# Moving ten taps of one channel group of the 31-tap depthwise convolution from the Vector engine to GpSimd in the GLU loop

A Trainium2 kernel in raw Bass, reviewed for correctness before it was run.

## The reference

~~~python
import jax, jax.numpy as jnp
from jax import lax
import numpy as np
import math
D_MODEL = 2048
BATCH = 1
SEQ = 256
DEPTH = 1
CHUNK = 64
PLE_DIM = 256
DN_HEADS = 16
DN_HEAD_DIM = 128
DN_WIDTH = DN_HEADS * DN_HEAD_DIM
SHORT_CONV = 4
CONV_CH = D_MODEL
CONV_KERNEL = 31
N_BRANCHES = 2
EPS = 1e-6
IN_SIZES = (3 * DN_WIDTH,
            DN_WIDTH,
            DN_HEADS,
            DN_HEADS,
            2 * CONV_CH,
            CONV_CH,
            N_BRANCHES * D_MODEL)
IN_COLS = sum(IN_SIZES)
def _split_points():
    return np.cumsum(np.array(IN_SIZES))[:-1].tolist()
def rmsnorm(x, g):
    xf = x.astype(jnp.float32)
    y = xf * lax.rsqrt(jnp.mean(xf * xf, axis=-1, keepdims=True) + EPS)
    return (y * g.astype(jnp.float32)).astype(x.dtype)
def layernorm(x, g, b):
    xf = x.astype(jnp.float32)
    mu = jnp.mean(xf, axis=-1, keepdims=True)
    var = jnp.mean(jnp.square(xf - mu), axis=-1, keepdims=True)
    y = (xf - mu) * lax.rsqrt(var + EPS)
    return (y * g.astype(jnp.float32) + b.astype(jnp.float32)).astype(x.dtype)
def l2norm(x):
    return x * lax.rsqrt(jnp.sum(x * x, axis=-1, keepdims=True) + EPS)
def causal_depthwise_conv(x, w):
    K = w.shape[0]
    xp = jnp.pad(x, ((0, 0), (K - 1, 0), (0, 0)))
    return lax.conv_general_dilated(
        xp, w[:, None, :].astype(x.dtype), window_strides=(1,), padding='VALID',
        dimension_numbers=('NWC', 'WIO', 'NWC'), feature_group_count=x.shape[-1])
def gated_delta_chunked(q, k, v, g, beta):
    B, S, H, Dk = q.shape
    nc = S // CHUNK
    def to_chunks(t):
        t = t.reshape((B, nc, CHUNK, H) + t.shape[3:])
        return jnp.moveaxis(t, 3, 1)
    q, k, v = to_chunks(q) * (Dk ** -0.5), to_chunks(k), to_chunks(v)
    g, beta = to_chunks(g), to_chunks(beta)
    gc = jnp.cumsum(g, axis=-1)
    idx = jnp.arange(CHUNK)
    causal = idx[:, None] >= idx[None, :]
    strict = idx[:, None] > idx[None, :]
    decay = jnp.exp(jnp.where(causal, gc[..., :, None] - gc[..., None, :], -jnp.inf))
    kb = k * beta[..., None]
    A = jnp.einsum('bhnid,bhnjd->bhnij', kb, k) * decay * strict
    eye = jnp.eye(CHUNK, dtype=jnp.float32)
    T = lax.linalg.triangular_solve(eye + A, jnp.broadcast_to(eye, A.shape),
                                    left_side=True, lower=True, unit_diagonal=True)
    u = jnp.einsum('bhnij,bhnjd->bhnid', T, v * beta[..., None])
    w = jnp.einsum('bhnij,bhnjd->bhnid', T, kb * jnp.exp(gc)[..., None])
    qk = jnp.einsum('bhnid,bhnjd->bhnij', q, k) * decay
    q_dec = q * jnp.exp(gc)[..., None]
    g_last = gc[..., -1]
    k_end = k * jnp.exp(g_last[..., None] - gc)[..., None]
    xs = tuple(jnp.moveaxis(t, 2, 0) for t in (u, w, qk, q_dec, k_end, g_last))
    def step(Sst, inp):
        u_n, w_n, qk_n, qd_n, ke_n, gl_n = inp
        v_new = u_n - jnp.einsum('bhid,bhde->bhie', w_n, Sst)
        o = jnp.einsum('bhid,bhde->bhie', qd_n, Sst) + jnp.einsum('bhij,bhje->bhie', qk_n, v_new)
        Sst = Sst * jnp.exp(gl_n)[..., None, None] + jnp.einsum('bhid,bhie->bhde', ke_n, v_new)
        return Sst, o
    S0 = jnp.zeros((B, H, Dk, v.shape[-1]), jnp.float32)
    _, o = lax.scan(step, S0, xs)
    return jnp.transpose(o, (1, 0, 3, 2, 4)).reshape(B, S, H, v.shape[-1])
def first_inputs(seed: int = 0) -> dict:
    key = jax.random.key(seed)
    ks = jax.random.split(key, 24)
    f32 = jnp.float32
    nrm = lambda k, shape, s: jax.random.normal(k, shape, f32) * s
    gain = lambda k, shape: 1.0 + 0.05 * jax.random.normal(k, shape, f32)
    dt = jnp.exp(jax.random.uniform(ks[7], (DEPTH, DN_HEADS), f32, np.log(1e-3), np.log(1e-1)))
    return {
        "x": nrm(ks[0], (BATCH, SEQ, D_MODEL), 1.0),
        "p": nrm(ks[1], (DEPTH, BATCH, SEQ, PLE_DIM), 1.0),
        "g_pre": gain(ks[2], (DEPTH, D_MODEL)),
        "w_in": nrm(ks[3], (DEPTH, D_MODEL, IN_COLS), D_MODEL ** -0.5),
        "b_gate": nrm(ks[4], (DEPTH, N_BRANCHES * D_MODEL), 0.02),
        "w_conv_qkv": nrm(ks[5], (DEPTH, SHORT_CONV, 3 * DN_WIDTH), SHORT_CONV ** -0.5),
        "a_log": jnp.log(jax.random.uniform(ks[6], (DEPTH, DN_HEADS), f32, 1.0, 16.0)),
        "dt_bias": dt + jnp.log(-jnp.expm1(-dt)),
        "g_dn_out": gain(ks[8], (DEPTH, DN_HEAD_DIM)),
        "w_dw": nrm(ks[9], (DEPTH, CONV_KERNEL, CONV_CH), CONV_KERNEL ** -0.5),
        "b_dw": nrm(ks[10], (DEPTH, CONV_CH), 0.02),
        "ln_g": gain(ks[11], (DEPTH, CONV_CH)),
        "ln_b": nrm(ks[12], (DEPTH, CONV_CH), 0.02),
        "w_br_a": nrm(ks[13], (DEPTH, DN_WIDTH, D_MODEL), DN_WIDTH ** -0.5),
        "w_br_b": nrm(ks[14], (DEPTH, CONV_CH, D_MODEL), CONV_CH ** -0.5),
        "w_out": nrm(ks[15], (DEPTH, D_MODEL, D_MODEL), D_MODEL ** -0.5),
        "g_post": gain(ks[16], (DEPTH, D_MODEL)),
        "w_ple_gate": nrm(ks[17], (DEPTH, D_MODEL, D_MODEL), D_MODEL ** -0.5),
        "w_ple_proj": nrm(ks[18], (DEPTH, PLE_DIM, D_MODEL), PLE_DIM ** -0.5),
        "g_ple": gain(ks[19], (DEPTH, D_MODEL)),
    }
def first_block(x, p, g_pre, w_in, b_gate, w_conv_qkv, a_log, dt_bias, g_dn_out, w_dw, b_dw,
              ln_g, ln_b, w_br_a, w_br_b, w_out, g_post, w_ple_gate, w_ple_proj, g_ple):
    B, S, _ = x.shape
    f32 = jnp.float32
    for i in range(DEPTH):
        h = rmsnorm(x, g_pre[i])
        proj = h @ w_in[i]
        qkv, z_a, b_raw, a_raw, glu_in, z_b, gate_logits = jnp.split(proj, _split_points(), axis=-1)
        qkv = jax.nn.silu(causal_depthwise_conv(qkv, w_conv_qkv[i]))
        q, k, v = jnp.split(qkv, 3, axis=-1)
        heads = lambda t: t.reshape(B, S, DN_HEADS, DN_HEAD_DIM).astype(f32)
        q, k, v = l2norm(heads(q)), l2norm(heads(k)), heads(v)
        beta = jax.nn.sigmoid(b_raw.astype(f32))
        g_log = -jnp.exp(a_log[i].astype(f32)) * jax.nn.softplus(a_raw.astype(f32) + dt_bias[i].astype(f32))
        o_a = gated_delta_chunked(q, k, v, g_log, beta)
        o_a = rmsnorm(o_a, g_dn_out[i]).reshape(B, S, DN_WIDTH).astype(x.dtype) * jax.nn.silu(z_a)
        y_a = o_a @ w_br_a[i]
        u = jax.nn.glu(glu_in, axis=-1)
        u = causal_depthwise_conv(u, w_dw[i]) + b_dw[i]
        u = jax.nn.silu(layernorm(u, ln_g[i], ln_b[i])) * jax.nn.silu(z_b)
        y_b = u @ w_br_b[i]
        gate_a, gate_b = jnp.split(jax.nn.sigmoid(gate_logits + b_gate[i]), N_BRANCHES, axis=-1)
        mixed = (gate_a * y_a + gate_b * y_b) @ w_out[i]
        x = x + rmsnorm(mixed, g_post[i])
        e = p[i] @ w_ple_proj[i]
        x = x + rmsnorm(jax.nn.sigmoid(x @ w_ple_gate[i]) * e, g_ple[i])
    return x
N_HEADS = 16
QK_NOPE_DIM = 128
ROPE_DIM = 64
V_HEAD_DIM = 128
Q_LORA_RANK = 512
KV_LORA_RANK = 512
MLA_WIDTH = N_HEADS * V_HEAD_DIM
CONV_WIDTH = D_MODEL
CONV_K = 3
ROPE_THETA = 10000.0
RMS_EPS = 1e-6
BLOCK_Q = 128
IN_SPLIT = [
    Q_LORA_RANK,
    KV_LORA_RANK,
    ROPE_DIM,
    MLA_WIDTH,
    CONV_WIDTH,
    CONV_WIDTH,
    CONV_WIDTH,
    CONV_WIDTH,
    D_MODEL,
    D_MODEL,
]
IN_TOTAL = sum(IN_SPLIT)
def _rmsnorm(x, g):
    xf = x.astype(jnp.float32)
    r = lax.rsqrt(jnp.mean(xf * xf, axis=-1, keepdims=True) + RMS_EPS)
    return (xf * r * g.astype(jnp.float32)).astype(x.dtype)
def _rope_tables(positions):
    inv_freq = ROPE_THETA ** (-jnp.arange(0, ROPE_DIM, 2, dtype=jnp.float32) / ROPE_DIM)
    ang = positions.astype(jnp.float32)[..., None] * inv_freq
    return jnp.cos(ang), jnp.sin(ang)
def _apply_rope(x, cos, sin):
    xf = x.astype(jnp.float32)
    x1, x2 = jnp.split(xf, 2, axis=-1)
    out = jnp.concatenate([x1 * cos - x2 * sin, x1 * sin + x2 * cos], axis=-1)
    return out.astype(x.dtype)
def _causal_mla_attention(q_nope, q_rope, k_nope, k_rope, v):
    b, s, h, _ = q_nope.shape
    nb = s // BLOCK_Q
    scale = 1.0 / math.sqrt(QK_NOPE_DIM + ROPE_DIM)
    qn_blocks = q_nope.reshape(b, nb, BLOCK_Q, h, QK_NOPE_DIM).transpose(1, 0, 2, 3, 4)
    qr_blocks = q_rope.reshape(b, nb, BLOCK_Q, h, ROPE_DIM).transpose(1, 0, 2, 3, 4)
    key_pos = jnp.arange(s, dtype=jnp.int32)
    def one_block(args):
        qn, qr, blk = args
        sc = (jnp.einsum('bqhd,bkhd->bhqk', qn, k_nope)
              + jnp.einsum('bqhr,bkr->bhqk', qr, k_rope)).astype(jnp.float32) * scale
        q_pos = blk * BLOCK_Q + jnp.arange(BLOCK_Q, dtype=jnp.int32)
        mask = key_pos[None, :] <= q_pos[:, None]
        sc = jnp.where(mask[None, None], sc, -jnp.inf)
        p = jax.nn.softmax(sc, axis=-1).astype(v.dtype)
        return jnp.einsum('bhqk,bkhd->bqhd', p, v)
    out = lax.map(one_block, (qn_blocks, qr_blocks, jnp.arange(nb, dtype=jnp.int32)))
    return out.transpose(1, 0, 2, 3, 4).reshape(b, s, h, V_HEAD_DIM)
def second_inputs(seed: int = 0) -> dict:
    key = jax.random.key(seed)
    ks = jax.random.split(key, 16)
    f32 = jnp.float32
    def w(k, shape, fan_in):
        return jax.random.normal(k, shape, f32) * (fan_in ** -0.5)
    def gain(k, n):
        return 1.0 + 0.02 * jax.random.normal(k, (n,), f32)
    x = jax.random.normal(ks[0], (BATCH, SEQ, D_MODEL), f32)
    start = jax.random.randint(ks[1], (BATCH, 1), 0, 1024, dtype=jnp.int32)
    positions = start + jnp.arange(SEQ, dtype=jnp.int32)[None, :]
    return {
        "x": x,
        "positions": positions,
        "pre_norm_g": gain(ks[2], D_MODEL),
        "w_in": w(ks[3], (D_MODEL, IN_TOTAL), D_MODEL),
        "q_a_norm_g": gain(ks[4], Q_LORA_RANK),
        "w_q_b": w(ks[5], (Q_LORA_RANK, N_HEADS * (QK_NOPE_DIM + ROPE_DIM)), Q_LORA_RANK),
        "kv_a_norm_g": gain(ks[6], KV_LORA_RANK),
        "w_kv_b": w(ks[7], (KV_LORA_RANK, N_HEADS * (QK_NOPE_DIM + V_HEAD_DIM)), KV_LORA_RANK),
        "conv_w": w(ks[8], (CONV_K, CONV_WIDTH), CONV_K),
        "w_o_mla": w(ks[9], (MLA_WIDTH, D_MODEL), MLA_WIDTH),
        "w_o_conv": w(ks[10], (CONV_WIDTH, D_MODEL), CONV_WIDTH),
        "w_out": w(ks[11], (D_MODEL, D_MODEL), D_MODEL),
        "post_norm_g": gain(ks[12], D_MODEL),
    }
def second_block(x, positions, pre_norm_g, w_in, q_a_norm_g, w_q_b, kv_a_norm_g, w_kv_b,
              conv_w, w_o_mla, w_o_conv, w_out, post_norm_g):
    b, s, _ = x.shape
    cos, sin = _rope_tables(positions)
    for _layer in range(DEPTH):
        h = _rmsnorm(x, pre_norm_g)
        proj = jnp.einsum('bsd,de->bse', h, w_in)
        cuts = [int(c) for c in np.cumsum(IN_SPLIT)[:-1]]
        (q_a, c_kv, k_rope, z_mla, c_in, b_gate, c_gate, z_conv,
         g_mla, g_conv) = jnp.split(proj, cuts, axis=-1)
        q = jnp.einsum('bsr,re->bse', _rmsnorm(q_a, q_a_norm_g), w_q_b)
        q = q.reshape(b, s, N_HEADS, QK_NOPE_DIM + ROPE_DIM)
        q_nope, q_rope = q[..., :QK_NOPE_DIM], q[..., QK_NOPE_DIM:]
        kv = jnp.einsum('bsr,re->bse', _rmsnorm(c_kv, kv_a_norm_g), w_kv_b)
        kv = kv.reshape(b, s, N_HEADS, QK_NOPE_DIM + V_HEAD_DIM)
        k_nope, v = kv[..., :QK_NOPE_DIM], kv[..., QK_NOPE_DIM:]
        q_rope = _apply_rope(q_rope, cos[:, :, None, :], sin[:, :, None, :])
        k_rope = _apply_rope(k_rope, cos, sin)
        attn = _causal_mla_attention(q_nope, q_rope, k_nope, k_rope, v)
        attn = attn.reshape(b, s, MLA_WIDTH) * jax.nn.silu(z_mla)
        y_mla = jnp.einsum('bse,ed->bsd', attn, w_o_mla)
        u = c_gate * c_in
        u_pad = jnp.pad(u, ((0, 0), (CONV_K - 1, 0), (0, 0)))
        conv = sum(conv_w[k] * u_pad[:, k:k + s] for k in range(CONV_K))
        y_conv = jnp.einsum('bse,ed->bsd', b_gate * conv * jax.nn.silu(z_conv), w_o_conv)
        merged = jax.nn.sigmoid(g_mla) * y_mla + jax.nn.sigmoid(g_conv) * y_conv
        out = jnp.einsum('bsd,de->bse', merged, w_out)
        x = x + _rmsnorm(out, post_norm_g)
    return x
def setup_inputs(seed=0):
    out = dict(first_inputs(seed))
    for name, value in second_inputs(seed + 1).items():
        if name != "x":
            out[name + "_2"] = value
    return out
def reference(
    x, p, g_pre, w_in, b_gate, w_conv_qkv, a_log, dt_bias, g_dn_out, w_dw, b_dw, ln_g, ln_b,
    w_br_a, w_br_b, w_out, g_post, w_ple_gate, w_ple_proj, g_ple, positions_2, pre_norm_g_2,
    w_in_2, q_a_norm_g_2, w_q_b_2, kv_a_norm_g_2, w_kv_b_2, conv_w_2, w_o_mla_2, w_o_conv_2,
    w_out_2, post_norm_g_2,
):
    x = first_block(
        x, p, g_pre, w_in, b_gate, w_conv_qkv, a_log, dt_bias, g_dn_out, w_dw, b_dw, ln_g, ln_b,
        w_br_a, w_br_b, w_out, g_post, w_ple_gate, w_ple_proj, g_ple,
    )
    return second_block(
        x, positions_2, pre_norm_g_2, w_in_2, q_a_norm_g_2, w_q_b_2, kv_a_norm_g_2, w_kv_b_2,
        conv_w_2, w_o_mla_2, w_o_conv_2, w_out_2, post_norm_g_2,
    )
_drawn_inputs = setup_inputs
def setup_inputs(seed=0):
    import zlib
    import numpy as np
    out = dict(_drawn_inputs(seed))
    spreads = {}
    factors = {'b_gate': 8.0,
     'b_dw': 2.892,
     'ln_b': 6.536,
     'pre_norm_g_2': 2.822,
     'q_a_norm_g_2': 8.0,
     'kv_a_norm_g_2': 8.0,
     'post_norm_g_2': 5.432}
    for name, (base, spread) in spreads.items():
        noise = np.random.default_rng([zlib.crc32(name.encode()), seed]).standard_normal(out[name].shape)
        drawn = base * np.exp(spread * noise) if base else spread * noise
        out[name] = __import__('jax').numpy.asarray(drawn.astype(out[name].dtype))
    for name, factor in factors.items():
        out[name] = (out[name] * factor).astype(out[name].dtype)
    return out
~~~

## The kernel before

This version passed the check below.

Parts that the change does not touch are left out, as marked.

~~~python
from contextlib import ExitStack
import concourse.bass as bass
from concourse import mybir
ALU = mybir.AluOpType
ACT = mybir.ActivationFunctionType
AX = mybir.AxisListType
F32 = mybir.dt.float32
F32R = mybir.dt.float32r
I32 = mybir.dt.int32
P = 128
TOK = 256
TT = TOK // P
D = 2048
KT = D // P
NB = 512
NJ = D // NB
CT = NB // P
CHUNK_KT = 4
CHUNK = CHUNK_KT * NB
HALF = CHUNK // 2
RAW = 4
HL = 4
LEAD = 3
LO_CREDIT = 2 * RAW
EPS = 1e-6
ROW_BYTES = 512
OWN_BYTES = 49 * 1024
HEADS, DK = 16, 128
SEQ_CHUNK = 64
GH = 4
TURNS = [h for m in range(GH // 2) for h in (m, m + GH // 2)]
TAPS = 31
LEVELS = 5
NCH = TOK // SEQ_CHUNK
SCAN = 2 * (NCH - 1)
CHUNK_ROWS = [slice(c * SEQ_CHUNK, (c + 1) * SEQ_CHUNK) for c in range(TOK // 2 // SEQ_CHUNK)]
EARLY, LATE = slice(0, SEQ_CHUNK // 2), slice(SEQ_CHUNK // 2, SEQ_CHUNK)
BLK = SEQ_CHUNK // 2
BLOCKS = [slice(b * BLK, (b + 1) * BLK) for b in range(P // BLK)]
TURN = 32
TURN_LANDED = 16 * (P // TURN)
TURNS_YA = NJ
TURNS_FC = TURNS_YA + NJ - 1
TURNS_YC = TURNS_FC + 2 * NJ
MTR_YA, MTR_ATTN, MTR_Y = 0, 1, 1 + NJ
PRAW_LANDED = 3 * 16 * (P // TURN)
SHORT = 4
PLE = 256
C_QKV = 0
C_Z = 3 * D
C_BA = C_Z + D
C_GLU = C_BA + 2 * HEADS
C_ZB = C_GLU + 2 * D
C_GATE = C_ZB + D
LORA = 512
NOPE, ROPE, VD = 128, 64, 128
QH = NOPE + ROPE
KVH = NOPE + VD
TAPS2 = 3
SCORES = 3 * P
C2_QA = 0
C2_KV = LORA
C2_KR = 2 * LORA
C2_ZM = C2_KR + ROPE
C2_CIN = C2_ZM + D
C2_BG = C2_CIN + D
C2_CG = C2_BG + D
C2_ZC = C2_CG + D
C2_GM = C2_ZC + D
C2_GC = C2_GM + D
ROPE_THETA = 10000.0
TWO_PI = 6.283185307179586
TWO_PI_1, TWO_PI_2, TWO_PI_3 = 6.28125, 0.001934051513671875, 1.255665914356996e-06
PI_BELOW = 3.1415925
ATT_SCALE = (NOPE + ROPE) ** -0.5
R_DW, R_BDW, R_LNG, R_LNB, R_GPRE, R_GPRE2, R_CW2, R_SC = 0, 31, 32, 33, 34, 35, 36, 40
N_ROWS = R_SC + 3 * SHORT
# ... lines 78 to 80 left out
OP_M, OP_ATTN, OP_Y = 0, NJ, 2 * NJ
ROWS_X = TT
ROWS_PLE = ROWS_X + TT * NJ
TANH_ZB, TANH_Z, TANH_PLE, TANH_ZC, TANH_ZM = 0, NJ, 2 * NJ, 3 * NJ, 4 * NJ
ONCE_TAPS, ONCE_RDIAG, ONCE_P_LO, ONCE_KR, ONCE_KR_SCALED, ONCE_KRT = range(1, 7)
# ... lines 86 to 89 left out
MASK_IDENT, MASK_TRI, MASK_LVL, MASK_CAUSAL = range(1, 5)
PREP_GPRE, PREP_NARROW, PREP_BA, PREP_PC, PREP_GLOG, PREP_KEND, PREP_ANGLE = range(1, 8)
TABLE_SOFTPLUS, TABLE_EXP, TABLE_KEND, TABLE_SIN = range(1, 5)
TR_GAINS, TR_NARROW, TR_ROWS = range(1, 4)
SMALL_DECAYS, SMALL_SUM, SMALL_MEAN, SMALL_RSTD, SMALL_P = range(1, 6)
ROW_SLOT = P // KT
SLOT_GAINS, SLOT_SC = R_LNG // ROW_SLOT, R_SC // ROW_SLOT
N_GAINS = R_CW2 + 3 - R_LNG
SLOTS = SLOT_SC + 2
AT_ROWS2 = N_ROWS % ROW_SLOT * KT
R2_QA, R2_KV, R2_DN, N_ROWS2 = 0, 4, 8, 9
OWN = ((8, 0, 12, (12, 15), 15, 16), (16, 0, 20, (20, 22), 23, 24), (24, 0, 31, (27, 29), 30, 31))
OWN_FIRST = ((8, 9, 10, (11, 15), 16, 19), (16, 20, 21, (22, 24), 25, 27), (24, 25, 26, (27, 29), 30, 31))
OWN_BANKS_FIRST = (2, 0, 0)
V_CONV = (4, 8)
LN_MEAN = 29
LN_NORM = (5, 6, 7, 8)
LN_VALUE = (6, 6, 7, 8, 9, 10, 11, 12, 14, 14, 15, 17, 19, 20, 22, 23)
LN_SILU, LN_GATE, LN_HI, LN_LO = (9, 13, 18, 24), (10, 14, 19, 26), (11, 15, 20, 27), (12, 17, 21, 28)
PARTS = 64 / D
# ... lines 110 to 154 left out
class Chain:
    def __init__(self, eng, sem):
        self.eng, self.sem, self.n = eng, sem, 0
    def inc(self, ins):
        ins.then_inc(self.sem, 1)
        self.n += 1
    def wait(self, lag=0):
        if self.n > lag:
            self.eng.wait_ge(self.sem, self.n - lag)
    def link(self, ins):
        self.inc(ins)
        self.wait()
    def step(self):
        self.eng.sem_inc(self.sem, 1)
        self.n += 1
        self.wait()
    def restart(self):
        if self.n:
# ... lines 173 to 175 left out
def build_layer(nc, t, out):
    PH, HALVES = plan()
    ctx = ExitStack()
    sems = {}
    def sem(name):
        if name not in sems:
            sems[name] = ctx.enter_context(nc.semaphore(name))
        return sems[name]
    def sb(name, shape, dt=F32, stack=ctx):
        return stack.enter_context(nc.sbuf_tensor(name, shape, dt))
    def dram(name, shape, dt=F32):
        return nc.dram_tensor(name, shape, dt, kind="Internal").ap()
# ... lines 188 to 202 left out
    turn_dram = dram("turn_spill", (TOK, NB))
    p_dram = dram("softmax_spill", (P, GH * SCORES))
    x2_dram = dram("residual_spill", (TOK, D))
    with ctx:
        ident = sb("ident", [P, P])
        tri_incl = sb("tri_incl", [P, P])
        strict_lo = sb("strict_lo", [P, P])
        same = sb("same", [P, P])
        half_ones = sb("half_ones", [P, 2, P])
        lvl = sb("lvl", [P, LEVELS - 1, BLK])
        ident_b = sb("ident_b", [P, BLK])
        own_half = sb("own_half", [P, 2])
        m1u = sb("m1u", [P, SEQ_CHUNK])
        tri_c, ident_c = sb("tri_c", [P, SEQ_CHUNK]), sb("ident_c", [P, SEQ_CHUNK])
        ones_mean = sb("ones_mean", [P, P])
        pc = sb("pc", [P, KT, N_ROWS])
        pc2 = sb("pc2", [P, N_ROWS2])
        lnh = sb("lnh", [P, KT, 2])
        neg_half = sb("neg_half", [P, 1])
        beta = sb("beta", [P, TT, HEADS])
        qbeta = sb("qbeta", [P, TT, HEADS])
        glog = sb("glog", [P, TT, HEADS])
        egc = sb("egc", [P, TT, HEADS])
        egcT = sb("egcT", [P, TT * HEADS])
        kend = sb("kend", [P, TT, HEADS])
        egl = sb("egl", [P, TT, 2, HEADS])
        cos_t, sin_t = sb("cos_t", [P, TT, ROPE // 2]), sb("sin_t", [P, TT, ROPE // 2])
        stat = sb("stat", [P, 64])
        def to_row(name):
            gap = -nc.sbuf_base % ROW_BYTES
            if gap:
                sb(name, [P, gap // 4])
        to_row("pad_small")
        raw = sb("raw", [P, RAW, CHUNK])
        w_hi = sb("w_hi", [P, HL, HALF], F32R)
        w_lo = sb("w_lo", [P, HL, HALF], F32R)
        r1h, r1l = sb("r1h", [P, KT, TOK], F32R), sb("r1l", [P, KT, TOK], F32R)
        arena_at = nc.sbuf_base
        assert arena_at % ROW_BYTES == 0 and OWN_BYTES % ROW_BYTES == 0
        with ExitStack() as st:
            s1 = lambda n, shape, dt=F32: sb(n, shape, dt, st)
            upad = s1("upad", [P, CT, TAPS - 1 + TOK])
            ycur = s1("ycur", [P, CT, TOK])
            sg = s1("sg", [P, TT, NB])
            u = s1("u", [P, TT, NB])
            gtA, gtB = s1("gtA", [P, TT, NB]), s1("gtB", [P, TT, NB])
            bgt = s1("bgt", [P, 2, NB])
            th0 = s1("th0", [P, TT, NB])
            sz0 = s1("sz0", [P, TT, NB])
            narrow_t = sz0[:, 0, 0:TOK]
            lvl_wide = th0[:].rearrange("p t n -> p (t n)")[:, 0:(LEVELS - 1) * P].rearrange("p (l n) -> p l n", l=LEVELS - 1)
            m1u_wide = th0[:].rearrange("p t n -> p (t n)")[:, (LEVELS - 1) * P:LEVELS * P]
            pcw = s1("pcw", [P, CT, TAPS + 1])
            bat = s1("bat", [P, TT, 2 * HEADS])
            ba_tmp = s1("ba_tmp", [P, 6, TT, HEADS])
            ba_const = s1("ba_const", [P, 2, HEADS])
            rope_f = s1("rope_f", [P, 6, TT, ROPE // 2])
            pos_i = s1("pos_i", [P, TT], I32)
            pos_f = s1("pos_f", [P, TT])
            inv_f = s1("inv_f", [P, ROPE // 2])
            own_end = delta_at = arena_at + OWN_BYTES
            s1("pad_to_delta", [P, (own_end - nc.sbuf_base) // 4])
            with ExitStack() as st2:
                xt = sb("xt", [P, TT, D], F32, st2)
                crow = sb("crow", [P, SLOTS, P], F32, st2)
            y = s1("y", [P, KT, TOK])
            szT = s1("szT", [P, KT, TOK])
            lnsq = s1("lnsq", [P, CT, TOK])
            lnt = s1("lnt", [P, CT, TOK])
            luh, lul = s1("luh", [P, CT, TOK], F32R), s1("lul", [P, CT, TOK], F32R)
            var = s1("var", [P, TT])
            rows = s1("rows", [P, TOK])
            rdiag = s1("rdiag", [P, TT, P])
        with ExitStack() as st:
            s1 = lambda n, shape, dt=F32: sb(n, shape, dt, st)
            praw = s1("praw", [P, TT, NB])
            cpad = s1("cpad", [P, GH, SHORT - 1 + TOK])
            cy = s1("cy", [P, GH, TOK])
            cth = s1("cth", [P, TT, NB])
            kT, us = s1("kT", [P, GH, TOK]), s1("us", [P, TT, GH, DK])
            ktok, qT = s1("ktok", [P, TT, GH, DK]), s1("qT", [P, GH, TOK])
            kbe, ke = s1("kbe", [P, TT, GH, DK]), s1("ke", [P, TT, GH, DK])
            vb = s1("vb", [P, TT, GH, DK])
            sz = s1("sz", [P, TT, GH, DK])
            wq4 = s1("wq4", [P, 3, GH, SHORT])
            dcol = s1("dcol", [P, 13, TT, GH])
            degl = s1("degl", [P, TT, 2, GH])
# ... lines 290 to 356 left out
        acc = ctx.enter_context(nc.psum_tensor("acc", [P, 2, TT, NB], F32))
        X = ctx.enter_context(nc.psum_tensor("aux", [P, 4, NB], F32))
# ... lines 359 to 367 left out
        def _(sp):
# ... lines 369 to 378 left out
            def load_block(ph, bl, w, col, i=0, cl=None):
                cl = 4 * bl if cl is None else cl
                for c in range(KT // CHUNK_KT):
                    load(ph, cl + c, w[:, CHUNK_KT * c:CHUNK_KT * (c + 1), bass.ds(col, NB)], i)
            for x in range(TT):
                sp.dma_start(xt[:, x], tok(t["x"][0])[:, x]).then_inc(sem(f"x_landed{x}"), 16)
# ... lines 385 to 393 left out
            load_block(PH["GLU0"], 0, w_in, C_GLU + D)
            taps, whole = rows(t["w_dw"][0]), TAPS // ROW_SLOT
            sp.dma_start(crow[:, 0:whole], taps[0:whole * P].rearrange("(s p) c -> p s c", p=P)).then_inc(sem("rows_landed"), 16)
            sp.dma_start(place(whole * ROW_SLOT, TAPS % ROW_SLOT), taps[whole * P:]).then_inc(sem("rows_landed"), 16)
            sp.dma_start(place(R_BDW, 1), rows(t["b_dw"])).then_inc(sem("rows_landed"), 16)
            short = rows(t["w_conv_qkv"][0])
# ... lines 400 to 429 left out
            with sp.Fori(0, NJ) as i:
                ph = PH["FC"]
                load(ph, 0, w_q_b[:, :, bass.ds(i * (GH * QH), NB)], i)
                load(ph, 1, w_q_b[:, :, bass.ds(i * (GH * QH) + (GH * QH - NB), NB)], i)
                load(ph, 2, w_kv_b[:, :, bass.ds(i * (GH * KVH), NB)], i)
                load(ph, 3, w_kv_b[:, :, bass.ds(i * (GH * KVH) + NB, NB)], i)
                for n, col in enumerate((C2_CG, C2_CIN, C2_ZC, C2_BG)):
                    load_block(ph, None, w_in2, i * NB + col, i, cl=4 + 4 * n)
# ... lines 438 to 454 left out
        def _(pool):
# ... lines 456 to 506 left out
            c.link(g.affine_select(out=v[:, :, 1], in_=v[:, :, 1], compare_op=ALU.not_equal, fill=1.0, base=0,
                                   pattern=[[-2, P // 2]], channel_multiplier=1))
            for rows_ in CHUNK_ROWS:
                c.inc(g.tensor_copy(m1u[rows_], m1u_wide[rows_, rows_]))
                c.inc(g.tensor_copy(tri_c[rows_], tri_incl[rows_, rows_]))
                c.inc(g.tensor_copy(ident_c[rows_], ident[rows_, rows_]))
            c.wait()
            c.link(g.memset(own_half[:], 0.0))
            for b, block_rows in enumerate(BLOCKS):
                c.link(g.memset(own_half[block_rows, b % 2:b % 2 + 1], 1.0))
            for b in BLOCKS:
                c.link(g.tensor_copy(lvl[b], lvl_wide[b, :, b]))
                c.link(g.tensor_copy(ident_b[b], ident[b, b]))
            c.wait()
            pool.sem_inc(sem("mask_ready"), 1)
            def read_quarters(land, src, landed):
                for q in range(P // TURN):
                    pool.dma_start(land[q * TURN:(q + 1) * TURN].rearrange("p (m c) -> p m c", c=P),
                                   src[:, q * P:(q + 1) * P].rearrange("(m t) c -> t m c", t=TURN)).then_inc(landed, 16)
            def turn(src, land, n):
                pool.dma_start(tok(turn_dram), src).then_inc(sem("turn_out"), 16)
                pool.wait_ge(sem("turn_out"), 16 * n)
                read_quarters(land, turn_dram, sem("turn_landed"))
            def praw_out(i, n):
                pool.wait_ge(acc_free[n % 2], freed(PH["QKVZ"], n, i))
                c.step()
                pool.dma_start(tok(praw_dram[n]), praw[:]).then_inc(sem("praw_out"), 16)
            def praw_back(i, n):
                pool.wait_ge(sem("praw_out"), i * 48 + 16 * (n + 1) - 48)
                c.step()
                read_quarters(praw[:].rearrange("p t n -> p (t n)"), praw_dram[n], sem("praw_landed"))
            def bias(i):
                pool.dma_start(bgt[:, 0, :], t["b_gate"][0, bass.ds(i * NB, NB)].partition_broadcast(P)).then_inc(sem("bias_landed"), 16)
                pool.dma_start(bgt[:, 1, :], t["b_gate"][0, bass.ds(i * NB + D, NB)].partition_broadcast(P)).then_inc(sem("bias_landed"), 16)
            def gates_out(i):
                for kind, tile in ((0, gtA), (1, gtB)):
                    pool.wait_ge(sem(f"gate{kind}_ready"), i + 1)
                    pool.dma_start(gate_dram[kind, bass.ds(i, 1)].rearrange("a p n -> p (a n)"),
                                   tile[:].rearrange("p t n -> p (t n)")).then_inc(sem("gate_out"), 16)
            bias(0)
            c.restart()
            with pool.Fori(0, PH["GLU"].iters) as i:
                gates_out(i)
                pool.wait_ge(sem("gate_out"), 32 * i + 32)
                bias(i + 1)
            gates_out(3)
            pool.wait_ge(sem("egc_turned"), 1)
            for a in range(P // 32):
                pool.dma_start(egc_dram.rearrange("t h n -> (t h) n")[:, a * 32:(a + 1) * 32], egcT[a * 32:(a + 1) * 32]).then_inc(sem("egc_out"), 16)
            def turn_gate(j):
                pool.wait_ge(acc_free[j % 2], freed(PH["ZB"], j))
                if j:
                    pool.wait_ge(sem("szT_ready"), j)
                turn(sz0[:], u[:].rearrange("p t n -> p (t n)"), j + 1)
            pool.wait_ge(sem("uT_tr"), NJ)
            for j in range(NJ - 1):
                turn_gate(j)
            rsqrt(var[:], var[:], 1.0 / PARTS, sem("square_ready"), SQ_LN)
            turn_gate(NJ - 1)
            def ln_out(q):
                pool.wait_ge(sem("ln_lo"), q + 1)
                for n, tile in ((0, luh), (1, lul)):
                    pool.dma_start(uT_dram[n, q], tile[:].rearrange("p a b -> p (a b)")).then_inc(sem("uT_out"), 16)
            def inverse_norm(i, dst, src, n):
                pool.wait_ge(sem("qk_square"), i * 2 + (n + 1))
                c.step()
                c.link(g.tensor_scalar(dcol[:, src], dcol[:, src], 0.25, EPS, ALU.mult, ALU.add))
                c.link(g.tensor_tensor(dcol[:, dst], dcol[:, src], neg_half[:, 0:1].to_broadcast([P, TT, GH]), ALU.pow))
            def columns_q(i):
                heads = bass.ds(i * GH, GH)
                inverse_norm(i, 0, 8, 0)
                c.link(g.tensor_scalar(dcol[:, 0], dcol[:, 0], 0.5 * DK ** -0.5, None, ALU.mult))
                c.link(g.tensor_copy(dcol[:, 4], egc[:, :, heads]))
                c.link(g.tensor_copy(dcol[:, 7], glog[:, :, heads]))
                pool.sem_inc(sem("decay_cols"), 1)
            def columns_k(i, first):
                heads = bass.ds(i * GH, GH)
                if not first:
                    pool.wait_ge(sem("scan_ready"), i * SCAN)
                    c.step()
                c.inc(g.tensor_copy(degl[:], egl[:, :, :, heads]))
                c.link(g.tensor_copy(dcol[:, 3], dcol[:, 0]))
                c.link(g.tensor_tensor(dcol[:, 12], dcol[:, 3], dcol[:, 3], ALU.mult))
                inverse_norm(i, 1, 9, 1)
                c.inc(g.tensor_tensor(dcol[:, 6], dcol[:, 9], dcol[:, 1], ALU.mult))
                c.link(g.tensor_tensor(dcol[:, 2], dcol[:, 1], dcol[:, 1], ALU.mult))
                c.link(g.tensor_tensor(dcol[:, 1], dcol[:, 2], qbeta[:, :, heads], ALU.mult))
                c.link(g.tensor_tensor(dcol[:, 5], dcol[:, 1], kend[:, :, heads], ALU.mult))
                pool.sem_inc(sem("cols_ready"), 1)
            def decay_rows(i):
                heads = bass.ds(i * GH, GH)
                for x in range(TT):
                    pool.dma_start(egc_rep[:, :, x * P:(x + 1) * P], egc_dram[x, heads].partition_broadcast(P)).then_inc(sem("egc_landed"), 16)
# ... lines 600 to 607 left out
            def delta_out(d):
                pool.wait_ge(sem("oT_lo"), 2 * (d + 1))
                for n, tile in ((0, oh), (1, ol)):
                    pool.dma_start(oT_dram[n, bass.ds(d, 1)].rearrange("a p n -> p (a n)"),
                                   tile[:].rearrange("p a b -> p (a b)")).then_inc(sem("oT_out"), 16)
                pool.wait_ge(sem("oT_out"), 32 * (d + 1))
# ... lines 614 to 655 left out
            def load_gate(kind, j, n):
                src = gate_dram[kind, bass.ds(j, 1)].rearrange("a p n -> p (a n)")
                pool.dma_start(gth[n].rearrange("p t n -> p (t n)"), src).then_inc(sem(f"tile_landed{n}"), 16)
            pool.wait_ge(sem("gate_out"), 16 * 2 * NJ)
# ... lines 660 to 717 left out
            for i in range(NJ):
                turn_softmax(i)
                pool.wait_ge(sem("ost_ready"), i + 1)
                c.step()
                pool.dma_start(o_dram[bass.ds(i, 1)].rearrange("a p n -> p (a n)"), ost[:].rearrange("p t h d -> p (t h d)")).then_inc(sem("o_out"), 16)
                pool.wait_ge(sem("o_out"), i * 16 + 16)
                pool.sem_inc(sem("ost_free"), 1)
# ... lines 725 to 730 left out
                for n, r in enumerate((r1h, r1l)):
                    pool.dma_start(cT_dram[n, bass.ds(i, 1)].rearrange("a p n -> p (a n)"),
                                   r[:, 2 * CT:3 * CT].rearrange("p a b -> p (a b)")).then_inc(sem("cT_out"), 16)
                pool.wait_ge(sem("cT_out"), i * 32 + 32)
# ... lines 735 to 752 left out
        def _(act):
            c = Chain(act, sem("act_order"))
            A = nc.scalar.activation
# ... lines 756 to 818 left out
            def upad_copy(i):
                act.wait_ge(sem("uT_tr"), i + 1)
                c.inc(nc.scalar.copy(upad[:, 0:2, TAPS - 1:], X[:, 0].rearrange("p (a b) -> p a b", a=2)))
                c.link(nc.scalar.copy(upad[:, 2:4, TAPS - 1:], X[:, 1].rearrange("p (a b) -> p a b", a=2)))
                const = lambda a, r: pc[:, bass.ds(i * CT + a, 1), r:r + 1].rearrange("p a n -> p (a n)")
                for a in range(CT):
                    ins = A(ycur[:, a], upad[:, a, 0:TOK], ACT.Identity, scale=const(a, R_DW), bias=const(a, R_BDW))
                    if a < CT - 1:
                        c.inc(ins)
                sig(ins, "upad_ready", i + 1)
            def gate_tanh(kind, tile, ph, bl, i, value):
                act.wait_ge(acc_free[kind], freed(ph, bl, i))
# ... lines 831 to 897 left out
            def own(ph, hl, i, first):
                for n, (evac, _, pad, (_, conv_end), silu, back) in enumerate(OWN_FIRST if first else OWN):
                    if hl == back + 1 and n < 2:
# ... lines 901 to 911 left out
                        sig(ins, "tok_ready", i * 2 + (n + 1))
                        c.wait()
                for n, (evac, _, pad, (_, conv_end), silu, back) in enumerate(OWN_FIRST if first else OWN):
                    if hl == evac:
# ... lines 916 to 950 left out
            def delta(hl, dv):
# ... lines 952 to 990 left out
                if hl in (18, 20, 22, 24):
# ... lines 992 to 998 left out
                    sig(ins, "o_ready", dv(4, n + 1))
                    c.wait()
                if hl == 25:
                    sig(A(osq[:].rearrange("p t h d -> p (t h d)"), otok[:].rearrange("p t h d -> p (t h d)"), ACT.Square), "o_sq", dv(2, 1))
# ... lines 1003 to 1122 left out
            def projected(n):
                act.wait_ge(w_used, used(PH["PLEP"], 2 * n + 1))
                for x in range(TT):
                    c.inc(nc.scalar.copy(e[:, x, (2 * n + 1) * NB:(2 * n + 2) * NB], X[:, op_bank(OP_X1, n) + x]))
                c.wait()
                for x in range(TT):
                    nc.scalar.copy(e[:, x, 2 * n * NB:(2 * n + 1) * NB], acc[:, n, x]).then_inc(acc_free[n], 1)
# ... lines 1130 to 1253 left out
            for i in range(ph.iters):
                for hl in range(ph.hn):
# ... lines 1256 to 1258 left out
                    if hl == 8:
                        half_tanh(thm[:, :, bass.ds(i * NB, NB)], 0, used(ph, 7, i), half=half_rstd2)
                half_tanh(thc[:, :, bass.ds(i * NB, NB)], 1, used(ph, 15, i), half=half_rstd2)
            def z_tanh2(j):
                if j:
# ... lines 1264 to 1304 left out
        def _(dve):
            c = Chain(dve, sem("dve_order"))
            V = nc.vector
# ... lines 1308 to 1340 left out
            dve.sem_inc(lo_ready, LO_CREDIT)
            c.inc(V.memset(upad[:, :, 0:TAPS - 1], 0.0))
            c.wait()
            dve.sem_inc(sem("conv_done"), 1)
            for x in range(TT):
# ... lines 1346 to 1357 left out
            def rope_angles():
# ... lines 1359 to 1362 left out
                MAGIC = 1.5 * 2.0 ** 23
# ... lines 1364 to 1375 left out
            def columns():
# ... lines 1377 to 1379 left out
                c.link(V.tensor_copy(pc2[:], X[:, 1, (N_ROWS - R_SC) * KT:(N_ROWS - R_SC) * KT + N_ROWS2]))
                c.inc(V.tensor_scalar(pc[:, :, R_DW:R_DW + TAPS], pc[:, :, R_DW:R_DW + TAPS], 0.5, None, ALU.mult))
                c.inc(V.tensor_scalar(lnh[:], pc[:, :, R_LNG:R_LNG + 2], 0.5, None, ALU.mult))
                c.link(V.tensor_scalar(pc2[:, R2_DN:R2_DN + 1], pc2[:, R2_DN:R2_DN + 1], 0.5, None, ALU.mult))
# ... lines 1384 to 1402 left out
            def narrow_copy():
                dve.wait_ge(w_used, used(PH["BA"], 0))
                sig(V.tensor_copy(narrow_t[0:2 * HEADS], X[0:2 * HEADS, 3, 0:TOK]), "prep_ready", PREP_NARROW)
            def decays_in():
                dve.wait_ge(sem("rows_tr"), TR_NARROW)
                dve.wait_ge(sem("small_landed"), 64)
                ba = X[:, 3, 0:TT * 2 * HEADS].rearrange("p (t n) -> p t n", t=TT)
                a_in = bat[:, :, HEADS:2 * HEADS]
                c.inc(V.tensor_copy(bat[:, :, 0:HEADS], ba[:, :, 0:HEADS]))
                c.link(V.tensor_tensor(a_in, ba[:, :, HEADS:2 * HEADS], rep(ba_const[:, 1, :], TT), ALU.add))
                c.link(V.tensor_scalar(ba_tmp[:, 1], a_in, -1.0, None, ALU.mult))
                c.inc(V.tensor_tensor(ba_tmp[:, 2], ba_tmp[:, 1], a_in, ALU.min))
                c.link(V.tensor_scalar(ba_tmp[:, 5], a_in, 0.0, None, ALU.max))
                dve.sem_inc(sem("prep_ready"), 1)
            def decays_log():
                dve.wait_ge(sem("table_ready"), TABLE_SOFTPLUS)
                c.link(V.tensor_scalar(beta[:], ba_tmp[:, 0], 0.5, 0.5, ALU.mult, ALU.add))
                c.inc(V.tensor_scalar(qbeta[:], beta[:], 0.25, None, ALU.mult))
                c.link(V.tensor_tensor(ba_tmp[:, 5], ba_tmp[:, 5], ba_tmp[:, 4], ALU.add))
                c.link(V.scalar_tensor_tensor(glog[:], ba_tmp[:, 5], -1.0, rep(ba_const[:, 0, :], TT), ALU.mult, ALU.mult))
                dve.sem_inc(sem("prep_ready"), 1)
            def decays_end():
                dve.wait_ge(sem("table_ready"), TABLE_EXP)
                n16 = TT * HEADS
                kf = kend[:].rearrange("p t h -> p (t h)")
                c.link(V.tensor_copy(kf, X[:, 3, 96:96 + n16]))
                c.link(V.tensor_tensor(kf, kf, X[:, 3, 64:64 + n16], ALU.subtract))
                dve.sem_inc(sem("prep_ready"), 1)
                sig(V.transpose(egcT[:], egc[:].rearrange("p t h -> p (t h)")), "egc_turned", 1)
            def glu(ph, bl, i, sg_free, value):
                dve.wait_ge(acc_free[0], sg_free)
                if value is not None:
                    dve.wait_ge(sem("uT_tr"), value)
                gated(lambda x: u[:, x], lambda x: sg[:, x], 1, used(ph, 8 * bl + 7, i), freed(ph, bl, i))
            def gate_bias(kind, ph, bl, i, value):
                dve.wait_ge(sem("bias_landed"), 32 * value)
                dve.wait_ge(w_used, used(ph, 8 * bl + 7, i))
                for x in range(TT):
                    V.tensor_tensor((gtA, gtB)[kind][:, x], acc[:, kind, x], bgt[:, kind, :], ALU.add).then_inc(acc_free[kind], 1)
            def tap(k, cur, src, w, out):
                c.wait(tap.apart - 1)
                win = src[..., k:k + TOK]
                c.inc(V.scalar_tensor_tensor(out if k == TAPS - 1 else cur, win, w[:, k:k + 1], cur, ALU.mult, ALU.add))
            def conv_steps(steps, slot, first, last):
                n, m = len(steps), last - first + 1
                if first <= slot <= last:
                    for k, a, i in steps[n * (slot - first) // m:n * (slot - first + 1) // m]:
                        tap(k, ycur[:, a], upad[:, a], pcw[:, a, :], y[:, bass.ds(i * CT + a, 1)].rearrange("p a n -> p (a n)"))
            ph = PH["GLU0"]
            for hl in range(ph.hn):
                if hl + 2 < KT // 2:
                    x_lo(hl + 2)
                if hl in (1, 3):
                    x_scaled(2 + hl // 2)
                ahead(ph, hl)
            ahead(PH["BA"], 0)
            narrow_copy()
            ph = PH["GLU1"]
            for hl in range(ph.hn):
                ahead(ph, hl)
                if hl == 1:
                    decays_in()
                if hl == 2:
                    columns()
                if hl == 3:
                    decays_log()
                if hl == 6:
                    decays_end()
            glu(ph, 0, 0, freed(PH["GLU0"], 0), None)
            ph = PH["GLU"]
            c.restart()
            with dve.Fori(0, ph.iters) as i:
                steps = [(k, a, i) for k in range(1, TAPS) for a in range(CT)]
                tap.apart = CT
                for hl in range(ph.hn):
                    ahead(ph, hl, i)
                    if hl == 0:
                        c.link(V.tensor_copy(pcw[:], pc[:, bass.ds(i * CT, CT), 0:TAPS + 1]))
                    if hl == 4:
                        dve.wait_ge(sem("upad_ready"), i + 1)
                    if hl == 8:
                        gate_bias(0, ph, 0, i, i + 1)
                    if hl == 16:
                        gate_bias(1, ph, 1, i, i + 1)
                    conv_steps(steps, hl, 4, 31)
                c.wait()
                dve.sem_inc(sem("conv_done"), 1)
                glu(ph, 3, i, freed(ph, 2, i), i + 1)
                c.restart()
            ph = PH["GT3"]
            LAST = NJ - 1
            steps = [(k, a, LAST) for k in range(1, TAPS) for a in range(CT)]
            tap.apart = CT
            for hl in range(ph.hn):
                ahead(ph, hl)
                if hl == 0:
                    c.link(V.tensor_copy(pcw[:], pc[:, LAST * CT:, 0:TAPS + 1]))
                    rope_angles()
                if hl == 3:
                    rope_cosines()
                if hl == 4:
                    dve.wait_ge(sem("upad_ready"), NJ)
                if hl == 8:
                    gate_bias(0, ph, 0, 0, NJ)
                conv_steps(steps, hl, 4, 44)
            gate_bias(1, ph, 1, 0, NJ)
            ph = PH["ZB"]
            def z_gate(j):
                dve.wait_ge(sem("tanh_ready"), TANH_ZB + j + 1)
                gated(lambda x: sz0[:, x], lambda x: th0[:, x], j % 2, used(PH["ZB"], 8 * j + 7), freed(PH["ZB"], j))
            q4 = lambda tile, q: tile[:, CT * q:CT * (q + 1)]
            row4 = rep(rows[:], CT)
            def ln_centered(q):
                dve.wait_ge(sem("rows_ready"), 2)
                V.tensor_tensor(q4(y, q), q4(y, q), row4, ALU.subtract).then_inc(sem("ln_centered"), 1)
            def ln_norm(q):
                dve.wait_ge(sem("rows_ready"), 3)
                dve.wait_ge(sem("ln_centered"), NJ)
                V.tensor_tensor(q4(y, q), q4(y, q), row4, ALU.mult).then_inc(sem("ln_norm"), 1)
            def gate_turned(j):
                sig(turned(szT[:, j * CT:(j + 1) * CT], u[:].rearrange("p t n -> p (t n)"), j + 1), "szT_ready", j + 1)
            for hl in range(ph.hn):
                ahead(ph, hl)
                if at_block(hl, 1) is not None:
                    z_gate(at_block(hl, 1))
                if at_block(hl, 7) is not None:
                    gate_turned(at_block(hl, 7))
                conv_steps(steps, 16 + hl, 4, 44)
                if 16 + hl == 44:
                    c.wait()
                    dve.sem_inc(sem("conv_done"), 1)
                if hl == LN_MEAN + 2:
# ... lines 1535 to 1537 left out
            def short_conv(hl, n, conv, conv_end, value, tap0):
                if hl == conv:
                    dve.wait_ge(sem("cpad_ready"), value)
                    if tap0:
                        dve.wait_ge(sem("tap0_ready"), n + 1)
                steps, m = [(k, h) for k in range(tap0, SHORT) for h in range(GH)], conv_end - conv + 1
                for k, h in steps[len(steps) * (hl - conv) // m:len(steps) * (hl - conv + 1) // m]:
                    c.wait(GH - 1)
                    win, w = cpad[:, h, k:k + TOK], wq4[:, n, h, k:k + 1]
                    if k == 0:
                        c.inc(V.tensor_scalar(cy[:, h], win, w, None, ALU.mult))
                    else:
                        c.inc(V.scalar_tensor_tensor(cy[:, h], win, w, cy[:, h], ALU.mult, ALU.add))
                if hl == conv_end:
                    c.wait()
                    dve.sem_inc(sem("conv4_done"), 1)
            def own(ph, hl, i, tap0=0):
                if hl == 26:
                    c.link(V.tensor_copy(wq4[:, 2], pc[:, bass.ds(i * GH, GH), R_SC + 2:N_ROWS:3]))
                if hl == 0:
                    for n in range(2):
                        c.link(V.tensor_copy(wq4[:, n], pc[:, bass.ds(i * GH, GH), R_SC + n:N_ROWS:3]))
                    if tap0:
                        dve.sem_inc(sem("once_ready"), 1)
# ... lines 1562 to 1580 left out
            def delta(hl, dv):
# ... lines 1582 to 1587 left out
                if hl == 2:
                    sig(V.tensor_tensor(th(ke), th(ktok), over(col(5), DK), ALU.mult), "k_scaled", dv(1, 1))
                    c.wait()
                if hl == 3:
                    dve.wait_ge(sem("B_done"), dv(1, 1))
# ... lines 1593 to 1603 left out
                for l in range(LEVELS):
# ... lines 1605 to 1611 left out
                    if hl == 7 + 2 * l:
# ... lines 1613 to 1624 left out
                        if l < LEVELS - 1:
                            sig(V.transpose(uinv_b.rearrange("p m i -> p (m i)"), tinv_b.rearrange("p m i -> p (m i)")), "uinv_ready", dv(LEVELS, l + 2))
                        c.wait()
                if V_CONV[0] <= hl <= V_CONV[1]:
                    short_conv(hl, 2, *V_CONV, dv(3, 3), 0)
# ... lines 1630 to 1636 left out
                for n in range(NCH):
                    x, (rows, out_rows) = n // 2, scan_rows(n)
                    if hl == 17 + 2 * n and n:
# ... lines 1640 to 1645 left out
                        sig(ins, "scan_ready", dv(SCAN, 2 * n))
                        c.wait()
                    if hl == 18 + 2 * n and n < NCH - 1:
                        dve.wait_ge(sem("scan_done"), dv(SCAN, 2 * n + 1))
                        if n == 0:
                            sig(V.tensor_copy(state[:].rearrange("p h d -> p (h d)"), X[:, 0]), "scan_ready", dv(SCAN, 1))
                        else:
# ... lines 1653 to 1657 left out
                            sig(ins, "scan_ready", dv(SCAN, 2 * n + 1))
                            c.wait()
                if hl == 25:
                    dve.wait_ge(sem("o_sq"), dv(2, 1))
# ... lines 1662 to 1674 left out
            for hl in range(ph.hn):
# ... lines 1676 to 1688 left out
                if hl == 4:
                    dve.wait_ge(sem("rstd_ready"), RSTD_LN)
                    for x in range(TT):
                        c.inc(V.tensor_scalar(rdiag[:, x], ident[:], var[:, x:x + 1], float(D), ALU.mult, ALU.mult))
                    c.wait()
                    dve.sem_inc(sem("once_ready"), 1)
                if hl in LN_NORM:
# ... lines 1696 to 1938 left out
            for i in range(ph.iters):
                for hl in range(ph.hn):
# ... lines 1941 to 1949 left out
                    if hl == 0:
                        c.link(V.tensor_copy(wc2[:], pc[:, bass.ds(i * CT, CT), R_CW2:R_CW2 + TAPS2]))
                    if hl == 5:
                        dve.wait_ge(acc_free[1], freed(ph, 1, i))
# ... lines 1954 to 1984 left out
                    if hl in (30, 31):
                        steps = [(k, a) for k in range(TAPS2) for a in range(CT)]
                        for k, a in steps[6 * (hl - 30):6 * (hl - 29)]:
                            c.wait(CT - 1)
                            win, w = u2pad[:, a, k:k + TOK], wc2[:, a, k:k + 1]
                            if k == 0:
                                c.inc(V.tensor_scalar(c3[:, a], win, w, None, ALU.mult))
                            else:
                                c.inc(V.scalar_tensor_tensor(c3[:, a], win, w, c3[:, a], ALU.mult, ALU.add))
                    if hl == 33:
                        dve.wait_ge(sem("tanh_ready"), i + (TANH_ZC + 1))
# ... lines 1996 to 2084 left out
        def _(pe):
            T = nc.tensor
# ... lines 2087 to 2244 left out
            PAIRS = [(x, h) for x in range(TT) for h in range(GH)]
# ... lines 2246 to 2570 left out
_INS = ["x", "p", "g_pre", "w_in", "b_gate", "w_conv_qkv", "a_log", "dt_bias", "g_dn_out", "w_dw", "b_dw", "ln_g", "ln_b",
        "w_br_a", "w_br_b", "w_out", "g_post", "w_ple_gate", "w_ple_proj", "g_ple", "positions_2", "pre_norm_g_2", "w_in_2",
        "q_a_norm_g_2", "w_q_b_2", "kv_a_norm_g_2", "w_kv_b_2", "conv_w_2", "w_o_mla_2", "w_o_conv_2", "w_out_2", "post_norm_g_2"]
def kernel(**inputs):
# ... lines 2575 to 2579 left out
    PERMUTED = [*[(name, 0, NJ - 1) for name in ("w_br_a", "w_br_b", "w_o_mla_2", "w_o_conv_2", "b_gate")], ("b_gate", D, NJ - 1),
# ... lines 2581 to 2594 left out
    t = {name: nc.dram_tensor(f"in_{name}", a.shape, mybir.dt.from_np(a.dtype), kind="ExternalInput").ap() for name, a in arrays.items()}
    out = nc.dram_tensor("out", (1, TOK, D), F32, kind="ExternalOutput").ap()
# ... lines 2597 to 2600 left out
~~~

## The change

The 31-tap convolution keeps the Vector engine busy throughout the GLU loop while GpSimd mostly waits on gate DMAs. The change gives taps 21 to 30 of channel group 3 to GpSimd, which builds their sum in `ypool` through `yterm`. The Vector engine runs the rest of its own taps and adds `ypool` when it writes that group's row of `y`. Two new semaphores, `taps_copied` and `pool_taps`, tell GpSimd when the weights are in place and the Vector engine when the partial sum is ready.

~~~diff
--- before.py
+++ after.py
@@ -29,8 +29,9 @@
 SEQ_CHUNK = 64
 GH = 4
 TURNS = [h for m in range(GH // 2) for h in (m, m + GH // 2)]
 TAPS = 31
+POOL_TAPS, POOL_A = range(21, TAPS), 3
 LEVELS = 5
 NCH = TOK // SEQ_CHUNK
 SCAN = 2 * (NCH - 1)
 CHUNK_ROWS = [slice(c * SEQ_CHUNK, (c + 1) * SEQ_CHUNK) for c in range(TOK // 2 // SEQ_CHUNK)]
@@ -242,8 +243,9 @@
         with ExitStack() as st:
             s1 = lambda n, shape, dt=F32: sb(n, shape, dt, st)
             upad = s1("upad", [P, CT, TAPS - 1 + TOK])
             ycur = s1("ycur", [P, CT, TOK])
+            ypool, yterm = s1("ypool", [P, TOK]), s1("yterm", [P, TOK])
             sg = s1("sg", [P, TT, NB])
             u = s1("u", [P, TT, NB])
             gtA, gtB = s1("gtA", [P, TT, NB]), s1("gtB", [P, TT, NB])
             bgt = s1("bgt", [P, 2, NB])
@@ -546,8 +548,18 @@
             bias(0)
             c.restart()
             with pool.Fori(0, PH["GLU"].iters) as i:
                 gates_out(i)
+                pool.wait_ge(sem("taps_copied"), i + 1)
+                pool.wait_ge(sem("upad_ready"), i + 1)
+                for k in POOL_TAPS:
+                    win, w = upad[:, POOL_A, k:k + TOK], pcw[:, POOL_A, k:k + 1]
+                    if k == POOL_TAPS[0]:
+                        c.link(g.tensor_scalar(ypool[:], win, w, None, ALU.mult))
+                    else:
+                        c.link(g.tensor_scalar(yterm[:], win, w, None, ALU.mult))
+                        c.link(g.tensor_tensor(ypool[:], ypool[:], yterm[:], ALU.add))
+                pool.sem_inc(sem("pool_taps"), 1)
                 pool.wait_ge(sem("gate_out"), 32 * i + 32)
                 bias(i + 1)
             gates_out(3)
             pool.wait_ge(sem("egc_turned"), 1)
@@ -1442,8 +1454,12 @@
             def tap(k, cur, src, w, out):
                 c.wait(tap.apart - 1)
                 win = src[..., k:k + TOK]
                 c.inc(V.scalar_tensor_tensor(out if k == TAPS - 1 else cur, win, w[:, k:k + 1], cur, ALU.mult, ALU.add))
+            def add_pool_taps(i):
+                dve.wait_ge(sem("pool_taps"), i + 1)
+                c.wait(tap.apart - 1)
+                c.inc(V.tensor_tensor(y[:, bass.ds(i * CT + POOL_A, 1)].rearrange("p a n -> p (a n)"), ycur[:, POOL_A], ypool[:], ALU.add))
             def conv_steps(steps, slot, first, last):
                 n, m = len(steps), last - first + 1
                 if first <= slot <= last:
                     for k, a, i in steps[n * (slot - first) // m:n * (slot - first + 1) // m]:
@@ -1471,21 +1487,23 @@
             glu(ph, 0, 0, freed(PH["GLU0"], 0), None)
             ph = PH["GLU"]
             c.restart()
             with dve.Fori(0, ph.iters) as i:
-                steps = [(k, a, i) for k in range(1, TAPS) for a in range(CT)]
-                tap.apart = CT
+                steps = [(k, a, i) for k in range(1, TAPS) for a in range(CT) if a != POOL_A or k not in POOL_TAPS]
+                tap.apart = CT - 1
                 for hl in range(ph.hn):
                     ahead(ph, hl, i)
                     if hl == 0:
                         c.link(V.tensor_copy(pcw[:], pc[:, bass.ds(i * CT, CT), 0:TAPS + 1]))
+                        dve.sem_inc(sem("taps_copied"), 1)
                     if hl == 4:
                         dve.wait_ge(sem("upad_ready"), i + 1)
                     if hl == 8:
                         gate_bias(0, ph, 0, i, i + 1)
                     if hl == 16:
                         gate_bias(1, ph, 1, i, i + 1)
                     conv_steps(steps, hl, 4, 31)
+                add_pool_taps(i)
                 c.wait()
                 dve.sem_inc(sem("conv_done"), 1)
                 glu(ph, 3, i, freed(ph, 2, i), i + 1)
                 c.restart()
~~~

## The check

The check is the build for the chip, then a run in the instruction-level simulator with its race detector on. The run must end, and the outputs must be finite and agree with the reference within bounds. The ways it can end:

A. it passes
B. a data race: two accesses to the same memory (SBUF, PSUM or DRAM) that nothing orders, a PSUM bank conflict among them
C. a semaphore race: a wait that different increments can meet, or an increment or clear that is not ordered with a wait and can change what the wait sees
D. deadlock or hang: instructions wait on each other for ever, whether the build finds the cycle, the simulator stops, or the run times out
E. NaN or inf turns up in an output or on the way
F. wrong values: finite, but they differ from the reference by more than the check allows
G. a read of memory that was never written or still holds another tile's data, or an access out of bounds
H. the build refuses the kernel: no space, an operand or instruction that the hardware rules do not allow, or a check of the builder such as low-precision accumulation
I. the chip stops the program with an error

## The review, before the run

**GpSimd's own ordering (highest risk).** The new work uses `c.link`, which attaches an increment, adds one to the Python count `n`, and waits for the semaphore to reach `n`. There is one link for tap 21 and two for each of the other nine taps, so 19 in all.

`with pool.Fori(0, PH["GLU"].iters) as i` is a hardware loop whose body is traced once. Its waits are therefore the constants 1 to 19 on every trip. `c.restart()` stands before the loop, and the body ends with `bias(i + 1)` and no restart. The Vector loop, which also uses a chain, ends its body with `c.restart()`. The old Pool body contained no chain operation, so it did not need one.

- Trip 0: the semaphore climbs from 0 to 19 and each wait holds for its own instruction.
- Trip 1: the semaphore starts at 19, so waits for 1 to 19 all pass at once.
- Trip 2: it starts at about 38, with the same result.

In trip 1, `g.tensor_scalar(ypool[:], ...)`, `g.tensor_scalar(yterm[:], ...)` and `g.tensor_tensor(ypool[:], ypool[:], yterm[:], ALU.add)` go out with nothing between them. The add reads two tiles whose writes have not been waited for. The next tap then overwrites `yterm` while the add may still be reading it.

The Trainium skill's GPSIMD reference says completion gates only what waits on the instruction's semaphore and does not hold back the next Pool instruction. The kernel links every other dependent Pool pair, so its author treats program order alone as insufficient.

`pool.sem_inc(sem("pool_taps"), 1)` inherits the problem. In trips 1 and 2 it follows a wait that was already met, so the Vector engine's read of `ypool` is not ordered after the last Pool add either.

After the loop the Python count is 19 and the semaphore reaches 57. Later Pool links that continue from 20 are met early too, until a restart.

The semaphore itself has one producer, and the increment that meets each stale wait is definite. The unordered memory accesses therefore look likelier to be reported than a semaphore fault. A later clear could be unordered with increments in flight, but that comes after trip 1.

**Cross-engine handshakes, taking Pool completion as given.**
- `pcw`: written at `hl == 0` under `c.link`, then `taps_copied` rises. The next rewrite follows the Vector wait on `pool_taps`. The counts are `i + 1` on both sides.
- `upad`: the ACT copies end in a `c.link` before `upad_ready`, and the pad memset precedes `taps_copied`. The next copy needs `uT_tr`, hence a `u` that `glu` writes after `add_pool_taps` and `c.wait()`.
- `ypool` reuse: Pool's trip i+1 waits for `taps_copied` at i+2, which follows the Vector add and its wait.

**Deadlock.** Pool needs this trip's gates, weights and `upad`, none of which needs `pool_taps` of the same trip. `bias(i + 1)` is needed only at `hl == 8` of the next trip. No cycle is visible.

**Vector steps.** In taps 21 to 30 a group recurs after three instructions. `tap.apart = CT - 1` gives a lag of 2, which covers that. Group 3 never reaches tap 30 on the Vector engine, so `add_pool_taps` is the only writer of its `y` row. Each tap is counted once.

**Space.** The first-stage tiles come to about 40.7 KB, and the new pair adds 2 KB. `OWN_BYTES` is 50,176, so `pad_to_delta` stays positive. Tiles after `ycur` move by 2 KB relative to the later overlay. This is a smaller risk of unordered reuse, and it would also be a data race.

**Numerics and rules.** Everything is fp32 in SBUF, with `[P, 1]` scalars and windows inside 286 columns. Changing the summation order is harmless. GpSimd touches no PSUM.

The least trusted place is the Pool `Fori` body, with its chain links and no restart.

Chances: A 5%, B 75%, C 11%, D 2%, E 1%, F 3%, G 1%, H 1%, I 1%.

Forecast: B.

## The result

The version failed with a data race.

~~~text
RaceCondition: Single-core race (core 0)
READ(ypool) without proper synchronization with prior op WRITE(ypool) which is Pool instruction #91, but this READ is only synchronized with Pool instructions through #86.
Prior Instruction I-1091 :  PL TensorScalarPtr wait:S[upad_ready]>=R[Pool_tmp_1075] out=[dt.float32@ypool_set:[[256, 128], [1, 256]]] in=[dt.float32@upad_set+879:[[1144, 128], [1, 256]], dt.float32@pcw_set+117:[[128, 128], [1, 1]]] op0=AluOpType.mult reverse0=False op1=AluOpType.bypass reverse1=False apply_transpose=False is_tensor_scalar_addr=False is_scalar_tensor_tensor=False is_tensor_tensor_scan=False negate_second_output=False  update:S[pool_order]++1
Current Instruction I-1095 :  PL TensorTensor wait:S[pool_order]>=2 out=[dt.float32@ypool_set:[[256, 128], [1, 256]]] in=[dt.float32@ypool_set:[[256, 128], [1, 256]], dt.float32@yterm_set:[[256, 128], [1, 256]]] op=AluOpType.add  update:S[pool_order]++1
~~~

## The repair

A later version passed the same check. Against the failing version:

~~~diff
--- before.py
+++ after.py
@@ -545,28 +545,30 @@
                     pool.wait_ge(sem(f"gate{kind}_ready"), i + 1)
                     pool.dma_start(gate_dram[kind, bass.ds(i, 1)].rearrange("a p n -> p (a n)"),
                                    tile[:].rearrange("p t n -> p (t n)")).then_inc(sem("gate_out"), 16)
             bias(0)
             c.restart()
             with pool.Fori(0, PH["GLU"].iters) as i:
                 gates_out(i)
                 pool.wait_ge(sem("taps_copied"), i + 1)
                 pool.wait_ge(sem("upad_ready"), i + 1)
+                c.step()
                 for k in POOL_TAPS:
                     win, w = upad[:, POOL_A, k:k + TOK], pcw[:, POOL_A, k:k + 1]
                     if k == POOL_TAPS[0]:
                         c.link(g.tensor_scalar(ypool[:], win, w, None, ALU.mult))
                     else:
                         c.link(g.tensor_scalar(yterm[:], win, w, None, ALU.mult))
                         c.link(g.tensor_tensor(ypool[:], ypool[:], yterm[:], ALU.add))
                 pool.sem_inc(sem("pool_taps"), 1)
                 pool.wait_ge(sem("gate_out"), 32 * i + 32)
                 bias(i + 1)
+                c.restart()
             gates_out(3)
             pool.wait_ge(sem("egc_turned"), 1)
             for a in range(P // 32):
                 pool.dma_start(egc_dram.rearrange("t h n -> (t h) n")[:, a * 32:(a + 1) * 32], egcT[a * 32:(a + 1) * 32]).then_inc(sem("egc_out"), 16)
             def turn_gate(j):
                 pool.wait_ge(acc_free[j % 2], freed(PH["ZB"], j))
                 if j:
                     pool.wait_ge(sem("szT_ready"), j)
                 turn(sz0[:], u[:].rearrange("p t n -> p (t n)"), j + 1)
~~~

## Which parts matter

Each of these was run through the same check:

- only the part of the repair at lines 554 to 554 (from `for k in POOL_TAPS:`) of the failing version: failed with a data race, as before
- only the part of the repair at lines 564 to 564 (from `gates_out(3)`) of the failing version: passed the check

## Why

**The fault.** The change puts chain operations into a hardware loop on Pool and never restarts the chain inside that loop. `Chain.link` attaches an increment of `pool_order`, raises the Python count `n`, and emits `wait_ge(self.sem, self.n - lag)` with that count as a constant.

The body of `with pool.Fori(0, PH["GLU"].iters) as i:` is built once. Tap 21 has one link and each of the other nine taps has two, so the body holds 19 links, and their waits are the constants 1 to 19 on every trip. The semaphore is not put back between trips.

- First trip: `c.restart()` before the loop has made count and semaphore agree. The semaphore climbs from 0 to 19, and each wait holds for the instruction just before it.
- Second trip: the semaphore already stands at 19. Every wait from 1 to 19 is met before the trip's first tap has run.

**The message.** The prior instruction is tap 21, `g.tensor_scalar(ypool[:], win, w, None, ALU.mult)`, which writes `ypool`. The current one is tap 22's `g.tensor_tensor(ypool[:], ypool[:], yterm[:], ALU.add)`, with `wait:S[pool_order]>=2`. Two is the right number only when counting from zero.

The numbers fit the trip boundary. The last wait of the first trip, for 19, covers its last add. Between that add and the next tap 21 stand two DMAs of `bias(i + 1)` and two of `gates_out(i)`. If DMAs are numbered and bare semaphore operations are not, the add is #86, the DMAs are #87 to #90, and tap 21 is #91.

The same spacing would also fit the loop's first entry, because `bias(0)` and `gates_out` stand there too. The runs exclude that reading: the restart at the end of the body cannot alter the first trip, yet alone it makes the version pass.

**What else is open.** The same stale waits leave the reads and rewrites of `yterm` unordered. They also let `pool.sem_inc(sem("pool_taps"), 1)` go out before the last add is complete, so `add_pool_taps` on the Vector engine may read an unfinished `ypool`. After the loop the Python count is 19 while the semaphore holds 19 per trip, so a later link can be met early as well. The run stopped at the first pair, so none of these was reported.

**The repair.** The part at line 564 adds `c.restart()` as the last statement of the body. Run alone, it passed. It makes count and semaphore agree at the start of each trip and after the loop, so waits 1 to 19 again mean this trip's instructions. That is a cure: it restores the order the links were written for. The Vector loop over the same phase already ends its body this way.

The part at line 554 adds `c.step()` before the taps. Run alone, it failed with a data race as before. Without a restart its own wait is also a constant that the first trip meets, and the later constants merely become 2 to 20. The check does not need it.

**Not settled.** Most of the body of `restart` is left out, so how it clears the semaphore, and how that clear is ordered, is not shown. The runs do not show what purpose `c.step()` serves.

## On a chip

The reported pair may be harmless on a chip: the Trainium skill's GPSIMD reference has each core serve its own 16 partitions of every instruction and measures stale reads only across cores, and these operations stay within their partitions. The stale waits also let `pool_taps` rise before the last Pool add is complete, so the Vector engine could add an unfinished `ypool` and give wrong values; that rests on the code, and whether the timing ever allows it is not run.

## The review in hindsight

The review forecast B and named the cause and the line of the main repair. The deciding step was to treat the Pool `Fori` body as built once and to carry real counts over the trip boundary: "Trip 1: the semaphore starts at 19, so waits for 1 to 19 all pass at once." Setting the Pool loop beside the Vector loop, which ends with `c.restart()`, confirmed it. The tool's message shows exactly such a pair, with `wait:S[pool_order]>=2`.

One supporting citation carries less than it may seem to. The review reports the GPSIMD reference correctly: completion does not hold back the next Pool instruction. But that page's warning concerns a Pool instruction reading partitions that a different core wrote, and these elementwise operations read the partitions they write. The forecast stood on the counts, not on that page.

"The kernel links every other dependent Pool pair" could not be checked in full, since many Pool lines are left out.

## What to carry to other kernels

When an instruction that counts on a semaphore is added to a hardware loop, write down the semaphore's value at the start of the second trip and compare it with the constants in the body's waits. Waits built from a Python-side count need the count and the semaphore brought back together between trips, or a term that grows with the trip; a restart before the loop covers only the first. An extra increment and wait inside the body does not help, because its constant goes stale in the same way. Check also what follows a stale wait: a bare increment that tells another engine the data is ready inherits the fault.
